# A change to a kernel

A Trainium2 kernel in Tile. Each change is traced through the code before it is run; then its result is given, and at the end why.

## The inputs

From the reference program:

~~~python
D_MODEL = 1024
BATCH = 1
SEQ = 512
DEPTH = 2
MIX_WIDTH = 2 * D_MODEL
SSD_WIDTH = D_MODEL
SSD_HEAD_DIM = 64
SSD_HEADS = SSD_WIDTH // SSD_HEAD_DIM
SSD_GROUPS = 4
SSD_STATE = 128
SSD_CHUNK = 128
CONV_WIDTH = 5
CONV_CH = SSD_WIDTH + 2 * SSD_GROUPS * SSD_STATE
S5_WIDTH = MIX_WIDTH - SSD_WIDTH
S5_GROUP_CH = 16
S5_GROUPS = S5_WIDTH // S5_GROUP_CH
S5_STATE = 64
D_FF = 4 * D_MODEL
IN_PROJ = SSD_WIDTH + CONV_CH + 2 * SSD_HEADS + S5_WIDTH
DEEPNORM_ALPHA = (2 * DEPTH) ** 0.25
DEEPNORM_BETA = (8 * DEPTH) ** -0.25
NORM_EPS = 1e-5
kernel_name = 'hybrid_ssd_s5_deepnorm_encoder'
_drawn_inputs = setup_inputs
def setup_inputs(seed: int = 0) -> dict:
    key = jax.random.key(seed)
    ks = jax.random.split(key, 32)
    f32 = jnp.float32
    nrm = lambda k, shape, s: jax.random.normal(k, shape, f32) * s
    L = DEPTH
    dt0 = jnp.exp(jax.random.uniform(ks[5], (L, 2, SSD_HEADS), f32, math.log(1e-3), math.log(1e-1)))
    n_idx = jnp.arange(S5_STATE, dtype=f32)
    return {
        'x': nrm(ks[0], (BATCH, SEQ, D_MODEL), 1.0),
        'ln_in_g': 1.0 + nrm(ks[1], (D_MODEL,), 0.02),
        'ln_in_b': nrm(ks[2], (D_MODEL,), 0.02),
        'w_in': nrm(ks[3], (L, D_MODEL, IN_PROJ), D_MODEL ** -0.5),
        'conv_w': nrm(ks[4], (L, CONV_WIDTH, CONV_CH), CONV_WIDTH ** -0.5),
        'conv_b': nrm(ks[6], (L, CONV_CH), 0.02),
        'dt_bias': dt0 + jnp.log(-jnp.expm1(-dt0)),
        'a_log': jnp.log(jax.random.uniform(ks[7], (L, 2, SSD_HEADS), f32, 1.0, 16.0)),
        'ssd_d': 1.0 + nrm(ks[8], (L, SSD_HEADS), 0.1),
        'ssd_norm_w': 1.0 + nrm(ks[9], (L, SSD_WIDTH), 0.02),
        's5_a_re': -0.5 + nrm(ks[10], (L, 2, S5_GROUPS, S5_STATE), 0.01),
        's5_a_im': jnp.pi * n_idx + nrm(ks[11], (L, 2, S5_GROUPS, S5_STATE), 0.01),
        's5_log_step': jax.random.uniform(ks[12], (L, 2, S5_GROUPS), f32, math.log(1e-3), math.log(1e-1)),
        's5_b_re': nrm(ks[13], (L, S5_GROUPS, S5_STATE, S5_GROUP_CH), (2 * S5_GROUP_CH) ** -0.5),
        's5_b_im': nrm(ks[14], (L, S5_GROUPS, S5_STATE, S5_GROUP_CH), (2 * S5_GROUP_CH) ** -0.5),
        's5_c_re': nrm(ks[15], (L, 2, S5_GROUPS, S5_GROUP_CH, S5_STATE), 0.5),
        's5_c_im': nrm(ks[16], (L, 2, S5_GROUPS, S5_GROUP_CH, S5_STATE), 0.5),
        's5_d': nrm(ks[17], (L, S5_WIDTH), 0.5),
        'w_glu': nrm(ks[18], (L, S5_WIDTH, S5_WIDTH), S5_WIDTH ** -0.5),
        'b_glu': nrm(ks[19], (L, S5_WIDTH), 0.02),
        's5_norm_w': 1.0 + nrm(ks[20], (L, S5_WIDTH), 0.02),
        'w_out': nrm(ks[21], (L, MIX_WIDTH, D_MODEL), MIX_WIDTH ** -0.5 * DEEPNORM_BETA),
        'ln1_g': 1.0 + nrm(ks[22], (L, D_MODEL), 0.02),
        'ln1_b': nrm(ks[23], (L, D_MODEL), 0.02),
        'w_mlp1': nrm(ks[24], (L, D_MODEL, D_FF), D_MODEL ** -0.5),
        'w_mlp2': nrm(ks[25], (L, D_FF, D_MODEL), D_FF ** -0.5 * DEEPNORM_BETA),
        'ln2_g': 1.0 + nrm(ks[26], (L, D_MODEL), 0.02),
        'ln2_b': nrm(ks[27], (L, D_MODEL), 0.02),
    }
def setup_inputs(seed=0):
    import zlib
    import numpy as np
    out = dict(_drawn_inputs(seed))
    spreads = {}
    factors = {'conv_b': 5.097,
     'ssd_d': 3.274,
     'ssd_norm_w': 7.838,
     's5_a_re': 8.0,
     'b_glu': 8.0,
     's5_norm_w': 8.0}
    for name, (base, spread) in spreads.items():
        noise = np.random.default_rng([zlib.crc32(name.encode()), seed]).standard_normal(out[name].shape)
        drawn = base * np.exp(spread * noise) if base else spread * noise
        out[name] = __import__('jax').numpy.asarray(drawn.astype(out[name].dtype))
    for name, factor in factors.items():
        out[name] = (out[name] * factor).astype(out[name].dtype)
    return out
~~~

## The kernel

This version passes the check below. Parts that the changes do not touch are left out, as marked.

~~~python
import math
from contextlib import ExitStack
import numpy as np
import concourse.bass as bass
import concourse.tile as tile
from concourse import mybir
from concourse._compat import with_exitstack
F32 = mybir.dt.float32
F32R = mybir.dt.float32r
I32 = mybir.dt.int32
AF = mybir.ActivationFunctionType
ALU = mybir.AluOpType
PSUM = mybir.MemoryType.PSUM if hasattr(mybir, "MemoryType") else bass.MemoryType.PSUM
DRAM = bass.MemoryType.DRAM
D = 1024
TC = dict(schedule_with_timeline_sim=True)
T = 512
L = 2
ALPHA = (2 * L) ** 0.25
EPS = 1e-5
LOG2E = 1.4426950408889634
MAGIC = 12582912.0
# ... lines 23 to 27 left out
CST = {"id": (0, 128), "U": (128, 256), "Lo": (256, 384), "mf": (384, 896), "mb": (896, 1408),
       "i16": (1408, 1424), "isf": (1424, 1425), "isb": (1425, 1426), "ones": (1426, 1554)}
NCST = 1554
SP = {"cw": (0, 80), "cb": (80, 96), "dtb": (96, 97), "alog": (97, 98), "D": (98, 106), "nw": (106, 114),
      "s5d": (114, 122), "bglu": (122, 130), "s5nw": (130, 138), "are": (138, 202), "aim": (202, 266),
      "lst": (266, 330)}
NSP = 330
@with_exitstack
def kernel_body(ctx: ExitStack, tc: tile.TileContext, A, out, depth=L, dbg=None):
    nc = tc.nc
    V, G, S, PE = nc.vector, nc.gpsimd, nc.scalar, nc.tensor
    dbg = dbg or {}
    def dump(name, ap):
        if name in dbg:
            nc.sync.dma_start(dbg[name], ap)
    per = ctx.enter_context(tc.tile_pool(name="per", bufs=1))
    wp = ctx.enter_context(tc.tile_pool(name="wp", bufs=3))
    ps = ctx.enter_context(tc.tile_pool(name="ps", bufs=1, space=bass.MemoryType.PSUM))
    dr = ctx.enter_context(tc.tile_pool(name="dr", bufs=1, space=DRAM))
    NB = {"mm": 3, "ss": 2, "s5": 3}
    def psum(tag, name, cols=512):
        return ps.tile([128, cols], F32, tag=tag, name=name, bufs=NB[tag], padded_shape=[128, 512])
    cst = per.tile([128, NCST], F32, tag="cst", name="cst")
    def C(n):
        a, b = CST[n]
        return cst[:, a:b]
    mhalf = per.tile([128, 4], F32, tag="mhalf", name="mhalf")
    G.memset(mhalf, -0.5)
    ident = C("id")
    def wunit(src, e=None):
        e = e or V
        raw = wp.tile([128, 1024], F32, tag="raw", name="raw", bufs=3)
        nc.sync.dma_start(raw, src)
        hi = wp.tile([128, 1024], F32R, tag="whi", name="whi")
        lo = wp.tile([128, 1024], F32R, tag="wlo", name="wlo")
        with tc.high_priority():
            S.activation(hi, raw, AF.Copy)
            e.tensor_tensor(lo, raw, hi.bitcast(F32), op=ALU.subtract)
        return hi, lo
    def mm3(o, sh, sl, mh, ml, first, last):
        PE.matmul(o, lhsT=sh, rhs=mh, start=first, stop=False)
        PE.matmul(o, lhsT=sh, rhs=ml, start=False, stop=False)
        PE.matmul(o, lhsT=sl, rhs=mh, start=False, stop=last)
    def new_hT():
        hi = per.tile([128, 8, T], F32R, tag="hThi", name="hThi")
        lo = per.tile([128, 8, T], F32R, tag="hTlo", name="hTlo")
        return hi, lo
    def proj_mms(o, w, act, t0, t1):
        for k in range(8):
            ks = slice(k * 128, (k + 1) * 128)
            mm3(o[:, t0:t1], w[0][:, ks], w[1][:, ks], act[k][0][:, t0:t1], act[k][1][:, t0:t1], k == 0, k == 7)
    def proj_tile(src, act, tag, name, e=None):
        w = wunit(src, e)
        o = psum(tag, name)
        proj_mms(o, w, act, 0, T)
        return o
    def proj_halves(srcs, act, tag, name):
        ws = [wunit(x) for x in srcs]
        os_ = [psum(tag, name) for _ in srcs]
        for hf in range(2):
            for w, o in zip(ws, os_):
                proj_mms(o, w, act, hf * 256, hf * 256 + 256)
        return os_
    def layer_norm(pool, h, t, gb, hT):
        x = h[t]
        st = pool.tile([128, 2, 6], F32, tag="st", name="st", bufs=2)
        for i in range(2):
            V.bn_stats(out=st[:, i], in_=x[:, i * 512:(i + 1) * 512])
        mv = pool.tile([128, 2], F32, tag="mv", name="mv", bufs=2)
        V.bn_aggr(out=mv, in_=st)
        ve = pool.tile([128, 1], F32, tag="ve", name="ve", bufs=2)
        V.tensor_scalar(ve, mv[:, 1:2], EPS, None, op0=ALU.add)
        rs = pool.tile([128, 1], F32, tag="rs", name="rs", bufs=2)
        G.tensor_tensor(rs, ve, mhalf[:, 0:1], op=ALU.pow)
        V.scalar_tensor_tensor(x, x, mv[:, 0:1], gb[:, 0], op0=ALU.subtract, op1=ALU.mult)
        V.scalar_tensor_tensor(x, x, rs, gb[:, 1], op0=ALU.mult, op1=ALU.add)
        if hT is None:
            return
        for q in range(2):
            p = psum("ss", "lnT")
            for k in range(4):
                kk = 4 * q + k
                PE.transpose(p[:, k * 128:(k + 1) * 128], x[:, kk * 128:(kk + 1) * 128], ident)
            pv = p.rearrange("p (k t) -> p k t", k=4)
            hi = hT[0][:, 4 * q:4 * q + 4, t * 128:(t + 1) * 128]
            lo = hT[1][:, 4 * q:4 * q + 4, t * 128:(t + 1) * 128]
            S.activation(hi, pv, AF.Copy)
            V.tensor_tensor(lo, pv, hi.bitcast(F32), op=ALU.subtract)
        S.activation(x, x, AF.Copy, scale=ALPHA)
    def load_gb(pool, i):
        gb = pool.tile([128, 2, D], F32, tag="gb", name="gb", bufs=1)
        nc.sync.dma_start(gb, A["ln"][i:i + 1].to_broadcast([128, 2, D]))
        return gb
    def acts(hT):
        return [(hT[0][:, k], hT[1][:, k]) for k in range(8)]
    def aexp(pool, e, o, x, n):
        def t(nm, dt=F32):
            return pool.tile([128, n], dt, tag="ae_" + nm, name="ae_" + nm, bufs=1)
# ... lines 126 to 135 left out
        V.scalar_tensor_tensor(o, q, 1.0, ii.bitcast(F32), op0=ALU.add, op1=ALU.mult)
    def params(l, pool):
        sp = per.tile([128, NSP], F32, tag="sp", name="sp", bufs=2)
        nc.sync.dma_start(sp, A["sp"][l])
        def P_(n, i=None):
            a, b = SP[n]
            return sp[:, a:b] if i is None else sp[:, a + i:a + i + 1]
        def t(nm, n=64):
            return pool.tile([128, n], F32, tag="pp_" + nm, name="pp_" + nm, bufs=1)
# ... lines 145 to 149 left out
        Acol = per.tile([128, 1], F32, tag="Acol", name="Acol", bufs=2)
# ... lines 151 to 153 left out
        V.tensor_tensor(x, P_("are"), step, op=ALU.mult)
# ... lines 155 to 167 left out
        pw = per.tile([128, 2, 2, 9, 32], F32, tag="pw", name="pw", bufs=1)
# ... lines 169 to 173 left out
        ta = pool.tile([128, 2, 4, 32], F32, tag="pp_ta", name="pp_ta", bufs=1)
        for m in (1, 2, 4):
            for dd in range(2):
# ... lines 177 to 179 left out
                orr, oi = pw[:, 0, dd, m + 1:2 * m + 1], pw[:, 1, dd, m + 1:2 * m + 1]
                t1, t2 = ta[:, 0, 0:m], ta[:, 1, 0:m]
                V.tensor_tensor(t1, ar, br, op=ALU.mult)
                V.tensor_tensor(t2, ai, bi, op=ALU.mult)
                V.tensor_tensor(orr, t1, t2, op=ALU.subtract)
                V.tensor_tensor(t1, ar, bi, op=ALU.mult)
                V.tensor_tensor(t2, ai, br, op=ALU.mult)
                V.tensor_tensor(oi, t1, t2, op=ALU.add)
        l8 = per.tile([128, 2, 2, 64], F32, tag="l8", name="l8", bufs=1)
        v4 = lambda a: a.rearrange("p (d q) -> p d q", d=2)
        for i in range(2):
            V.tensor_copy(v4(l8[:, 0, i]), pw[:, 0, :, 8])
        V.tensor_scalar(v4(l8[:, 1, 0]), pw[:, 1, :, 8], -1.0, None, op0=ALU.mult)
        V.tensor_copy(v4(l8[:, 1, 1]), pw[:, 1, :, 8])
        co = per.tile([128, 2, 64], F32, tag="co", name="co", bufs=1)
        den, nr, t1 = t("den"), t("nr"), t("t1")
        V.tensor_tensor(den, P_("are"), P_("are"), op=ALU.mult)
        V.tensor_tensor(t1, P_("aim"), P_("aim"), op=ALU.mult)
        V.tensor_tensor(den, den, t1, op=ALU.add)
        V.reciprocal(out=den, in_=den)
        V.tensor_scalar(v2(nr), pw[:, 0, :, 1], -1.0, None, op0=ALU.add)
        li = pw[:, 1, :, 1]
        V.tensor_tensor(co[:, 0], nr, P_("are"), op=ALU.mult)
# ... lines 203 to 205 left out
        V.tensor_tensor(v2(co[:, 1]), li, v2(P_("are")), op=ALU.mult)
# ... lines 207 to 209 left out
        pd = dr.tile([2, 2, 8, 32, 128], F32, tag="pd", name="pd", bufs=2)
        for ri in range(2):
# ... lines 212 to 217 left out
            rows = pool.tile([128, 4, 128], F32, tag="pp_rows", name="pp_rows", bufs=1)
# ... lines 219 to 223 left out
    def dt_prep(l, pool, hT, prm):
        wd = pool.tile([128, 8, 32], F32, tag="wd", name="wd", bufs=1)
# ... lines 226 to 234 left out
        def t(nm, n=128):
            return pool.tile([128, n], F32, tag="dt_" + nm, name="dt_" + nm, bufs=1)
# ... lines 237 to 239 left out
        S.activation(e, e, AF.Exp, scale=-1.0)
        V.tensor_scalar(z, e, 2.0, None, op0=ALU.add)
        V.reciprocal(out=z, in_=z)
        V.tensor_tensor(z, z, e, op=ALU.mult)
        V.tensor_tensor(z2, z, z, op=ALU.mult)
# ... lines 245 to 247 left out
        V.scalar_tensor_tensor(q, q, 1.0, z, op0=ALU.add, op1=ALU.mult)
        V.tensor_scalar(v, v, 0.0, None, op0=ALU.max)
        V.scalar_tensor_tensor(dt, q, 2.0, v, op0=ALU.mult, op1=ALU.add)
        a = z2
        V.tensor_scalar(a, dt, prm["A"], None, op0=ALU.mult)
# ... lines 253 to 266 left out
        V.tensor_tensor(dec, dec, dt, op=ALU.mult)
        ad = dr.tile([16, 2, 2, 4, 128], F32, tag="ad", name="ad", bufs=2)
# ... lines 269 to 275 left out
        V.tensor_scalar(tb, one, tot, None, op0=ALU.mult)
        PE.matmul(p[:, 256:384], lhsT=tb, rhs=ident, start=True, stop=True)
        fac = per.tile([128, 3, 4, 2, 16], F32, tag="fac", name="fac", bufs=1)
        S.activation(fac.rearrange("p a c d h -> p (a c d h)"), p[:, 0:384], AF.Copy)
        return dict(ad=ad, dtT=fac[:, 0], dec=fac[:, 1], tot=fac[:, 2])
    def s5_u(pool, o, Ud, m):
        us = per.tile([128, 8, 64], F32, tag="us", name="us", bufs=1)
        S.activation(us, o.rearrange("p (c j) -> p j c", j=8)[:, ::-1], AF.Copy)
        nc.scalar.dma_start(Ud[:, m].rearrange("j p c -> p j c"), us)
    def s5_loadU(pool, Ud, m0, n, bufs):
        U = pool.tile([128, 8 * n, 64], F32, tag="U", name="U", bufs=bufs)
        for j in range(8):
            nc.sync.dma_start(U[16 * j:16 * j + 16], Ud[j, m0:m0 + n].rearrange("m (g h) c -> h (m g) c", h=16))
        return U
    def s5_v(l, pool, prm, U, XV, m):
        B = pool.tile([128, 2, 512], F32, tag="Bv", name="Bv", bufs=1)
        nc.sync.dma_start(B.rearrange("p r c -> p (r c)"),
                          A["bb"][l, m].unsqueeze(0).to_broadcast([8, 16, 1024]))
        for dd in range(2):
            P = pool.tile([128, 2, 512], F32, tag="Pv", name="Pv", bufs=3)
# ... lines 296 to 298 left out
            W = pool.tile([128, 2, 512], F32, tag="Wv", name="Wv", bufs=2)
            t1 = pool.tile([128, 512], F32, tag="tv%d" % dd, name="tv", bufs=1)
# ... lines 301 to 304 left out
            if dd:
                t1 = pool.tile([128, 512], F32, tag="tv0", name="tv", bufs=1)
            V.tensor_tensor(W[:, 1], P[:, 0], B[:, 1], op=ALU.mult)
            V.tensor_tensor(t1, P[:, 1], B[:, 0], op=ALU.mult)
            V.tensor_tensor(W[:, 1], W[:, 1], t1, op=ALU.add)
            p = psum("s5", "v_ps")
            pv = p.rearrange("p (r q c) -> p r q c", r=2, q=4)
            for q in range(4):
                for ri in range(2):
                    for a in range(2):
                        g = 2 * q + a
                        u = U[:, 8 * (m % 4) + g]
                        if dd:
                            u = u[:, ::-1]
                        PE.matmul(pv[64 * a:64 * a + 64, ri, q], lhsT=W[:, ri, g * 64:(g + 1) * 64], rhs=u,
                                  start=True, stop=True, tile_position=(0, 64 * a))
            S.activation(XV[:, :, dd, 4 * m:4 * m + 4, 1:64], pv[:, :, :, 0:63], AF.Copy)
    def s5_scan(pool, prm, XV):
        l8 = prm["l8"]
        X = XV.rearrange("p r d q c -> p r (d q) c")
        for k in range(1, 63):
            t1 = pool.tile([128, 2, 64], F32, tag="sc1", name="sc1", bufs=1)
            t2 = pool.tile([128, 2, 64], F32, tag="sc2", name="sc2", bufs=1)
            V.tensor_tensor(t1, X[:, :, :, k], l8[:, 0], op=ALU.mult)
            V.tensor_tensor(t2, X[:, ::-1, :, k], l8[:, 1], op=ALU.mult)
            V.tensor_tensor(t1, t1, t2, op=ALU.add)
            V.tensor_tensor(X[:, :, :, k + 1], X[:, :, :, k + 1], t1, op=ALU.add)
    def s5_w(l, wy, pool, prm, KKd, m):
        P_, pw, co = prm["P"], prm["pw"], prm["co"]
        cb_ = wy.tile([128, 512], F32, tag="cb", name="cb", bufs=1)
        nc.sync.dma_start(cb_, A["cb"][l, m])
        cc = cb_[:, 0:256].rearrange("p (r d q h) -> p r d q h", r=2, d=2, q=4)
        bt = cb_[:, 256:512].rearrange("p (r q c) -> p r q c", r=2, q=4)
        cp = wy.tile([128, 2, 2, 4, 16], F32, tag="cp", name="cp", bufs=1)
        t1 = wy.tile([128, 2, 4, 16], F32, tag="tc1", name="tc1", bufs=1)
        t2 = wy.tile([128, 2, 4, 16], F32, tag="tc2", name="tc2", bufs=1)
        def cob(ri):
            return co[:, ri].rearrange("p (d q) -> p d q", d=2)[:, :, 4 * m:4 * m + 4].unsqueeze(3).to_broadcast(
                [128, 2, 4, 16])
        V.tensor_tensor(t1, cc[:, 0], cob(0), op=ALU.mult)
        V.tensor_tensor(t2, cc[:, 1], cob(1), op=ALU.mult)
        V.tensor_tensor(cp[:, 0], t1, t2, op=ALU.subtract)
        V.tensor_tensor(t1, cc[:, 0], cob(1), op=ALU.mult)
        V.tensor_tensor(t2, cc[:, 1], cob(0), op=ALU.mult)
        V.scalar_tensor_tensor(cp[:, 1], t1, -1.0, t2, op0=ALU.mult, op1=ALU.subtract)
        W = {}
        for dd in range(2):
            w = wy.tile([128, 2, 4, 8, 16], F32, tag="Wy", name="Wy", bufs=8)
            W[dd] = w
            def pb(ri):
                a = pw[:, ri, dd, 1:9, 4 * m:4 * m + 4].rearrange("p k q -> p q k")
                if dd:
                    a = a[:, :, ::-1]
                return a.unsqueeze(3).to_broadcast([128, 4, 8, 16])
            def cpb(i):
                return cp[:, i, dd].unsqueeze(2).to_broadcast([128, 4, 8, 16])
            t1 = wy.tile([128, 4, 8, 16], F32, tag="tw%d" % dd, name="tw", bufs=1)
            e = G if dd else V
            e.tensor_tensor(w[:, 0], cpb(0), pb(0), op=ALU.mult)
            e.tensor_tensor(t1, cpb(1), pb(1), op=ALU.mult)
            e.tensor_tensor(w[:, 0], w[:, 0], t1, op=ALU.add)
            e.tensor_tensor(w[:, 1], cpb(1), pb(0), op=ALU.mult)
            e.tensor_tensor(t1, cpb(0), pb(1), op=ALU.mult)
            e.tensor_tensor(w[:, 1], w[:, 1], t1, op=ALU.subtract)
        p = psum("s5", "kk_ps")
        for dd in range(2):
            for ri in range(2):
                for q in range(4):
                    PE.matmul(p[32 * q:32 * q + 32, 128 * dd:128 * dd + 128], lhsT=bt[:, ri, q],
                              rhs=W[dd][:, ri, q].rearrange("p i h -> p (i h)"),
                              start=(ri == 0), stop=(ri == 1), tile_position=(0, 32 * q))
        for dd in range(2):
            for ri in range(2):
                for q in range(4):
                    PE.matmul(p[32 * q:32 * q + 32, 256:272], lhsT=bt[:, ri, q], rhs=cp[:, ri, dd, q],
                              start=(dd == 0 and ri == 0), stop=(dd == 1 and ri == 1), tile_position=(0, 32 * q))
        kk = pool.tile([128, 240], F32, tag="kk", name="kk", bufs=2)
        V.scalar_tensor_tensor(kk[:, 112:128], C("i16"), P_("s5d", m), p[:, 256:272], op0=ALU.mult, op1=ALU.add)
        S.activation(kk[:, 0:112], p[:, 144:256], AF.Copy)
        S.activation(kk[:, 128:240], p[:, 0:112], AF.Copy)
        nc.scalar.dma_start(KKd[128 * m:128 * m + 128], kk)
        return W
    def s5_y(pool, Ud, XV, Gd, KKd, m, W):
        U = s5_loadU(pool, Ud, m, 2, 2)
        Gt = pool.tile([128, 16, 128], F32, tag="Gt", name="Gt", bufs=1)
        for j in range(8):
            nc.sync.dma_start(Gt[16 * j:16 * j + 16],
                              KKd[128 * m:128 * m + 256, 16 * j:16 * j + 128].rearrange("(g h) f -> h g f", h=16))
        gs = pool.tile([128, 8, 2, 64], F32, tag="gs", name="gs", bufs=2)
        for x in range(2):
            ya = psum("s5", "y_a")
            yb = psum("s5", "y_b")
            yv = [ya[:, 0:256].rearrange("p (q c) -> p q c", q=4), yb[:, 0:256].rearrange("p (q c) -> p q c", q=4)]
            for q in range(4):
                for a in range(2):
                    g = 8 * x + 2 * q + a
                    PE.matmul(yv[a][:, q], lhsT=Gt[:, g], rhs=U[:, g], start=True, stop=False)
                for dd in range(2):
                    for ri in range(2):
                        for a in range(2):
                            xs = XV[64 * a:64 * a + 64, ri, dd, 4 * (m + x) + q, 0:64]
                            if dd:
                                xs = xs[:, ::-1]
                            PE.matmul(yv[a][:, q],
                                      lhsT=W[m + x][dd][64 * a:64 * a + 64, ri, q].rearrange("p i h -> p (i h)"),
                                      rhs=xs, start=False, stop=(dd == 1 and ri == 1), tile_position=(64 * a, 0))
            for a in range(2):
                S.activation(gs[:, 4 * x:4 * x + 4, a], yv[a], AF.Gelu_apprx_tanh)
        for i in range(8):
            nc.scalar.dma_start(Gd[128 * m:128 * m + 256, i].rearrange("(g h) c -> h g c", h=16),
                                gs[16 * i:16 * i + 16].rearrange("p q a c -> p (q a) c"))
    def conv_tile(l, pool, act, prm, ti):
        P_ = prm["P"]
        o = proj_tile(A["wi"][l, ti], act, "mm", "xbc_ps", G)
        a = pool.tile([128, T], F32, tag="xbc", name="xbc", bufs=4)
        cw = P_("cw")
        wk = [cw[:, 5 * ti + k:5 * ti + k + 1] for k in range(5)]
        S.activation(a, o, AF.Identity, bias=P_("cb", ti), scale=wk[2])
        V.scalar_tensor_tensor(a[:, 1:], o[:, :T - 1], wk[1], a[:, 1:], op0=ALU.mult, op1=ALU.add)
        V.scalar_tensor_tensor(a[:, :T - 1], o[:, 1:], wk[3], a[:, :T - 1], op0=ALU.mult, op1=ALU.add)
        V.scalar_tensor_tensor(a[:, 2:], o[:, :T - 2], wk[0], a[:, 2:], op0=ALU.mult, op1=ALU.add)
        V.scalar_tensor_tensor(a[:, :T - 2], o[:, 2:], wk[4], a[:, :T - 2], op0=ALU.mult, op1=ALU.add)
        S.activation(a, a, AF.Silu)
        return a
    def to_rows(pool, src, tag, bufs):
        p = psum("s5", tag + "_ps")
        for c in range(4):
            PE.transpose(p[:, c * 128:(c + 1) * 128], src[:, c * 128:(c + 1) * 128], ident)
        o = pool.tile([128, 4, 128], F32, tag=tag, name=tag, bufs=bufs)
        S.activation(o, p.rearrange("p (c n) -> p c n", c=4), AF.Copy)
        return o
    def ssd_group(l, pool, act, prm, dtp, g, yd, ssq):
        P_ = prm["P"]
        BT = conv_tile(l, pool, act, prm, 8 + g)
        CT = conv_tile(l, pool, act, prm, 12 + g)
        B = to_rows(pool, BT, "Brow", 1)
        p = psum("s5", "cb_ps")
        for c in range(4):
            s = slice(c * 128, (c + 1) * 128)
            PE.matmul(p[:, s], lhsT=BT[:, s], rhs=CT[:, s], start=True, stop=True)
        CB = []
        for nm in ("U", "Lo"):
            t = pool.tile([128, 4, 128], F32, tag="CB" + nm, name="CB" + nm, bufs=1)
# ... lines 448 to 450 left out
        for j in range(2):
            ct = 2 * g + j
            xT = conv_tile(l, pool, act, prm, ct)
            X = to_rows(pool, xT, "Xrow", 1)
            St = []
            for dd in range(2):
                c0 = dd
                xd = pool.tile([128, 3, 2, 64], F32, tag="xd", name="xd", bufs=1)
# ... lines 459 to 461 left out
                sp_ = psum("s5", "st_ps")
                for i in range(3):
                    PE.matmul(sp_[:, i * 128:(i + 1) * 128], lhsT=B[:, c0 + i],
                              rhs=xd[:, i].rearrange("p h q -> p (h q)"), start=True, stop=True)
                s_ = pool.tile([128, 3, 128], F32, tag="S", name="S", bufs=3)
                order = [0, 1, 2] if dd == 0 else [2, 1, 0]
                S.activation(s_[:, order[0]], sp_[:, order[0] * 128:order[0] * 128 + 128], AF.Copy)
                for a_, b_ in ((order[0], order[1]), (order[1], order[2])):
                    for h in range(2):
                        V.scalar_tensor_tensor(
# ... lines 472 to 476 left out
            for h in range(2):
                hh = 2 * ct + h
                E = pool.tile([128, T], F32, tag="E", name="E", bufs=2)
                E2 = pool.tile([128, T], F32, tag="tmp", name="E2", bufs=3)
                abe = pool.tile([128, 2, 2, T], F32, tag="ab", name="ab", bufs=2)
# ... lines 482 to 488 left out
                w = pool.tile([128, 4, 128], F32, tag="w", name="w", bufs=1)
                w2 = pool.tile([128, 4, 128], F32, tag="tmp", name="w2", bufs=3)
# ... lines 491 to 509 left out
            V.scalar_tensor_tensor(y, xT, P_("D", ct), yp, op0=ALU.mult, op1=ALU.add)
            zp = proj_tile(A["wi"][l, 24 + ct], act, "mm", "z_ps", G)
            z = pool.tile([128, T], F32, tag="tmp", name="z", bufs=3)
# ... lines 513 to 520 left out
    def rms_col(ssq, name):
        p = psum("mm", "rms_ps", 4)
        for t in range(4):
            PE.matmul(p[:, t:t + 1], lhsT=ssq[:, t * 128:(t + 1) * 128], rhs=C("ones")[:, 0:1], start=True, stop=True)
        r = per.tile([128, 4], F32, tag="r_" + name, name="r_" + name, bufs=1)
        V.tensor_scalar(r, p[:, 0:4], 1.0 / D, EPS, op0=ALU.mult, op1=ALU.add)
        G.tensor_tensor(r, r, mhalf, op=ALU.pow)
        return r
    PT = ["mm", "mm", "mm", "ss"]
    def rows_proj(units, act, evac, last_done=None):
        for n in range(2):
            o = [psum(PT[t], "rp%d" % t) for t in range(4)]
# ... lines 533 to 544 left out
    def pool_(name, **kw):
        return tc.tile_pool(name=name, bufs=1, reuse_waits="tile", **kw)
    def h_tiles(pool):
        return [pool.tile([128, D], F32, tag="h%d" % t, name="h%d" % t, bufs=1) for t in range(4)]
    hd = dr.tile([4, 128, D], F32, tag="hd", name="hd", bufs=1)
    hT = new_hT()
    with pool_("ini") as pool:
# ... lines 552 to 556 left out
        for t in range(4):
            layer_norm(pool, h, t, gb, hT)
            nc.sync.dma_start(hd[t], h[t])
        prm = params(0, pool)
    for l in range(depth):
        act = acts(hT)
        P_ = prm["P"]
        Ud = dr.tile([8, 8, 128, 64], F32, tag="Ud", name="Ud", bufs=2)
        Gd = dr.tile([D, 8, 64], F32, tag="Gd", name="Gd", bufs=2)
        KKd = dr.tile([D, 240], F32, tag="KKd", name="KKd", bufs=2)
        yd = dr.tile([8, 128, T], F32, tag="yd", name="yd", bufs=2)
        with pool_("xv%d" % l) as xvp:
            XV = xvp.tile([128, 2, 2, 32, 64], F32, tag="XV", name="XV", bufs=1)
            G.memset(XV[:, :, :, :, 0:1], 0.0)
            ssq = per.tile([128, T], F32, tag="ssq", name="ssq", bufs=1)
            os_ = proj_halves([A["wi"][l, 16 + m] for m in range(3)], act, "mm", "u_ps")
            with pool_("dt%d" % l, side="right") as pool:
                dtp = dt_prep(l, pool, hT, prm)
            vgg = pool_("vg%d" % l, side="right")
            vg = vgg.__enter__()
            for m in range(8):
                o = os_[m] if m < 3 else proj_tile(A["wi"][l, 16 + m], act, "mm", "u_ps")
                s5_u(vg, o, Ud, m)
            for m in range(8):
                if m % 4 == 0:
                    U = s5_loadU(vg, Ud, m, 4, 1)
                s5_v(l, vg, prm, U, XV, m)
            s5_scan(per, prm, XV)
            with pool_("sd%d" % l) as pool:
                for g in range(4):
                    ssd_group(l, pool, act, prm, dtp, g, yd, ssq)
            vgg.__exit__(None, None, None)
            hpg = pool_("hp%d" % l, side="right")
            h = h_tiles(hpg.__enter__())
            for t in range(4):
                nc.sync.dma_start(h[t], hd[t])
            with pool_("sy%d" % l) as pool:
                W = {}
                for m in range(0, 10, 2):
                    for x in range(2):
                        if m < 8:
                            W[m + x] = s5_w(l, pool, pool, prm, KKd, m + x)
                    if m:
                        s5_y(pool, Ud, XV, Gd, KKd, m - 2, W)
                r1 = rms_col(ssq, "ssd")
                yT = new_hT()
                for k in range(8):
                    y = pool.tile([128, T], F32, tag="yl", name="yl", bufs=2)
                    nc.sync.dma_start(y, yd[k])
                    S.activation(yT[0][:, k], y, AF.Copy, scale=P_("nw", k))
                    V.scalar_tensor_tensor(yT[1][:, k], y, P_("nw", k), yT[0][:, k].bitcast(F32), op0=ALU.mult,
                                           op1=ALU.subtract)
                def ev_ssd(t, n, o):
                    hs = h[t][:, n * 512:(n + 1) * 512]
                    V.scalar_tensor_tensor(hs, o, r1[:, t:t + 1], hs, op0=ALU.mult, op1=ALU.add)
                rows_proj(A["wo"][l, 0], acts(yT), ev_ssd)
        with pool_("mo%d" % l) as pool:
            gT = []
            for k in range(8):
                gr = pool.tile([128, T], F32, tag="gr", name="gr", bufs=2)
                nc.sync.dma_start(gr, Gd[128 * k:128 * k + 128].rearrange("p i c -> p (i c)"))
                gh = pool.tile([128, T], F32R, tag="ahi", name="ahi", bufs=9)
                gl = pool.tile([128, T], F32R, tag="alo", name="alo", bufs=9)
                S.activation(gh, gr, AF.Copy)
                V.tensor_tensor(gl, gr, gh.bitcast(F32), op=ALU.subtract)
                gT.append((gh, gl))
            ssq = per.tile([128, T], F32, tag="ssq", name="ssq", bufs=1)
            vT = []
            for m in range(8):
                o = proj_tile(A["wg"][l, m], gT, "s5", "glu_ps")
                gr = pool.tile([128, T], F32, tag="gr", name="gr", bufs=2)
                nc.sync.dma_start(gr, Gd[128 * m:128 * m + 128].rearrange("p i c -> p (i c)"))
                sg = pool.tile([128, T], F32, tag="sg", name="sg", bufs=2)
                S.activation(sg, o, AF.Sigmoid, bias=P_("bglu", m))
                v = pool.tile([128, T], F32, tag="v", name="v", bufs=2)
                V.tensor_tensor(v.rearrange("p (c i) -> p i c", i=8), gr.rearrange("p (i c) -> p i c", i=8),
                                sg.rearrange("p (i c) -> p i c", i=8), op=ALU.mult)
                vh = pool.tile([128, T], F32R, tag="vhi", name="vhi", bufs=8)
                vl = pool.tile([128, T], F32R, tag="vlo", name="vlo", bufs=8)
                S.activation(vh, v, AF.Copy, scale=P_("s5nw", m))
                V.scalar_tensor_tensor(vl, v, P_("s5nw", m), vh.bitcast(F32), op0=ALU.mult, op1=ALU.subtract)
                S.activation(sg, v, AF.Square)
                if m == 0:
                    G.tensor_copy(ssq, sg)
# ... lines 641 to 646 left out
            def ev_s5(t, n, o):
                hs = h[t][:, n * 512:(n + 1) * 512]
                V.scalar_tensor_tensor(hs, o, r2[:, t:t + 1], hs, op0=ALU.mult, op1=ALU.add)
                if n == 1:
                    layer_norm(pool, h, t, gb, hT)
            rows_proj(A["wo"][l, 1], vT, ev_s5)
            act = acts(hT)
            gb = load_gb(pool, 2 + 2 * l)
            final = l == depth - 1
            hT = None if final else new_hT()
            def mlp_up(q):
                hid = []
                if q == 0:
                    os_ = proj_halves([A["w1"][l, m] for m in range(3)], act, "s5", "up_ps")
                for m in range(8):
                    o = os_[m] if q == 0 and m < 3 else proj_tile(A["w1"][l, 8 * q + m], act, "s5", "up_ps")
                    r = pool.tile([128, T], F32, tag="sg", name="hr", bufs=2)
                    S.activation(r, o, AF.Relu)
                    G.tensor_tensor(r, r, r, op=ALU.mult)
                    hh = pool.tile([128, T], F32R, tag="ahi", name="ahi", bufs=9)
                    hl = pool.tile([128, T], F32R, tag="alo", name="alo", bufs=9)
                    S.activation(hh, r, AF.Copy)
                    V.tensor_tensor(hl, r, hh.bitcast(F32), op=ALU.subtract)
                    hid.append((hh, hl))
                return hid
            for q in range(4):
                hid = mlp_up(q)
                def ev(t, n, o, q=q):
                    hs = h[t][:, n * 512:(n + 1) * 512]
                    V.tensor_tensor(hs, hs, o, op=ALU.add)
                    if q == 3 and n == 1:
                        layer_norm(pool, h, t, gb, hT)
                        if final:
                            nc.sync.dma_start(out[t * 128:(t + 1) * 128], h[t])
                        else:
                            nc.sync.dma_start(hd[t], h[t])
# ... lines 683 to 686 left out
def prepare(inp):
    f = lambda n: np.asarray(inp[n])
    o = {}
    o["x"] = f("x").reshape(T, D)
    def stat(w):
        l, k, n = w.shape
        return w.reshape(l, 8, 128, n // 128, 128).transpose(0, 3, 2, 1, 4).reshape(l, n // 128, 128, 1024)
    w = f("w_in")
    wx = stat(w[:, :, 1024:3072])
    wu = stat(w[:, :, 3104:])
    wz = stat(w[:, :, :1024])
    o["wi"] = np.concatenate([wx, wu, wz], axis=1)
    o["wd"] = w[:, :, 3072:3104].reshape(L, 8, 128, 32).transpose(0, 2, 1, 3)
    o["wg"] = stat(f("w_glu"))
    o["w1"] = stat(f("w_mlp1"))
    def mov(w):
        l, k, n = w.shape
        q = k // 1024
        return w.reshape(l, q, 4, 2, 128, 2, 512).transpose(0, 1, 5, 2, 4, 3, 6).reshape(l, q, 2, 4, 128, 1024)
    o["wo"] = mov(f("w_out"))
    o["w2"] = mov(f("w_mlp2"))
    o["ln"] = np.stack([np.stack([f("ln_in_g"), f("ln_in_b")])]
                       + [np.stack([f("ln%d_g" % i)[l], f("ln%d_b" % i)[l]]) for l in range(L) for i in (1, 2)])
    sp = np.zeros((L, 128, NSP), np.float32)
    def put(n, a):
        s, e = SP[n]
        sp[:, :, s:e] = a
    put("cw", f("conv_w").reshape(L, 5, 16, 128).transpose(0, 3, 2, 1).reshape(L, 128, 80))
    put("cb", f("conv_b").reshape(L, 16, 128).transpose(0, 2, 1))
    rows = lambda a: np.tile(a.reshape(L, 1, 32), (1, 4, 1)).reshape(L, 128, 1)
    put("dtb", rows(f("dt_bias")))
    put("alog", rows(f("a_log")))
    put("D", np.repeat(f("ssd_d"), 64, axis=1).reshape(L, 8, 128).transpose(0, 2, 1))
    col = lambda a: a.reshape(L, 8, 128).transpose(0, 2, 1)
    put("nw", col(f("ssd_norm_w")))
    put("s5d", col(f("s5_d")))
    put("bglu", col(f("b_glu")))
    put("s5nw", col(f("s5_norm_w")))
    ap = lambda a: a.reshape(L, 2, 32, 2, 64).transpose(0, 3, 4, 1, 2).reshape(L, 128, 64)
    put("are", ap(f("s5_a_re")))
    put("aim", ap(f("s5_a_im")))
    put("lst", ap(np.broadcast_to(f("s5_log_step")[..., None], (L, 2, 64, 64))))
    o["sp"] = sp
    cc = np.stack([f("s5_c_re"), f("s5_c_im")], 1)
    cc = cc.reshape(L, 2, 2, 8, 4, 2, 16, 64).transpose(0, 3, 5, 7, 1, 2, 4, 6).reshape(L, 8, 128, 256)
    bb = np.stack([f("s5_b_re"), f("s5_b_im")], 1)
    o["bb"] = bb.transpose(0, 4, 1, 2, 3).reshape(L, 16, 2, 8, 512).transpose(0, 3, 1, 2, 4).reshape(L, 8, 16, 1024)
# ... lines 734 to 741 left out
    def cput(n, a):
        i, j = CST[n]
        c[:, i:j] = a
# ... lines 745 to 747 left out
    cput("mf", np.tile(t > s, (1, 4)))
    cput("mb", np.tile(t < s, (1, 4)))
# ... lines 750 to 757 left out
def kernel(**inputs):
    import concourse.bacc as _bacc
    from concourse.bass_utils import run_bass_kernel_spmd as _run
    arrays = prepare(inputs)
    nc = _bacc.Bacc("TRN2", target_bir_lowering=False, num_devices=1)
    A = {n: nc.dram_tensor("in_" + n, a.shape, mybir.dt.from_np(a.dtype), kind="ExternalInput").ap()
         for n, a in arrays.items()}
    out = nc.dram_tensor("out_0_dram", (T, D), F32, kind="ExternalOutput").ap()
    with tile.TileContext(nc) as tc:
        kernel_body(tc, A, out)
    r = _run(nc, [{"in_" + n: a for n, a in arrays.items()}], core_ids=[0])
    return r.results[0]["out_0_dram"].reshape(1, T, D)
~~~

## The check

Each version is built for the chip and then run in the instruction-level simulator with its race detector on. The run must end, and the outputs must be finite and agree with the reference within bounds. A version can fail by a data race, a semaphore race, a deadlock, NaN or inf, wrong values, a read of memory that it has not written, or a refusal by the build. The simulator fills memory that was never written with NaN and refuses most reads of bytes that still belong to an earlier tile. Tile gives a tile its slot at its first write; tiles of one tag take their slots in the order in which the code first writes them, while other ready work may be reordered; a deadlock over slots is found when the kernel is built.

## Change 1, to the kernel above

~~~diff
--- before.py
+++ after.py
@@ -44,7 +44,7 @@
     wp = ctx.enter_context(tc.tile_pool(name="wp", bufs=3))
     ps = ctx.enter_context(tc.tile_pool(name="ps", bufs=1, space=bass.MemoryType.PSUM))
     dr = ctx.enter_context(tc.tile_pool(name="dr", bufs=1, space=DRAM))
-    NB = {"mm": 3, "ss": 2, "s5": 3}
+    NB = {"mm": 3, "ss": 1, "sm": 2, "s5": 2}
     def psum(tag, name, cols=512):
         return ps.tile([128, cols], F32, tag=tag, name=name, bufs=NB[tag], padded_shape=[128, 512])
     cst = per.tile([128, NCST], F32, tag="cst", name="cst")
@@ -104,7 +104,7 @@
         if hT is None:
             return
         for q in range(2):
-            p = psum("ss", "lnT")
+            p = psum("sm", "lnT")
             for k in range(4):
                 kk = 4 * q + k
                 PE.transpose(p[:, k * 128:(k + 1) * 128], x[:, kk * 128:(kk + 1) * 128], ident)
@@ -349,7 +349,7 @@
         V.scalar_tensor_tensor(cp[:, 1], t1, -1.0, t2, op0=ALU.mult, op1=ALU.subtract)
         W = {}
         for dd in range(2):
-            w = wy.tile([128, 2, 4, 8, 16], F32, tag="Wy", name="Wy", bufs=8)
+            w = wy.tile([128, 2, 4, 8, 16], F32, tag="Wy", name="Wy", bufs=6)
             W[dd] = w
             def pb(ri):
                 a = pw[:, ri, dd, 1:9, 4 * m:4 * m + 4].rearrange("p k q -> p q k")
@@ -384,35 +384,34 @@
         S.activation(kk[:, 128:240], p[:, 0:112], AF.Copy)
         nc.scalar.dma_start(KKd[128 * m:128 * m + 128], kk)
         return W
-    def s5_y(pool, Ud, XV, Gd, KKd, m, W):
-        U = s5_loadU(pool, Ud, m, 2, 2)
+    def s5_y(pool, Ud, XV, gF, KKd, m, W):
+        U = s5_loadU(pool, Ud, m, 2, 1)
         Gt = pool.tile([128, 16, 128], F32, tag="Gt", name="Gt", bufs=1)
         for j in range(8):
             nc.sync.dma_start(Gt[16 * j:16 * j + 16],
                               KKd[128 * m:128 * m + 256, 16 * j:16 * j + 128].rearrange("(g h) f -> h g f", h=16))
-        gs = pool.tile([128, 8, 2, 64], F32, tag="gs", name="gs", bufs=2)
+        gs = pool.tile([128, 8, 8, 16], F32, tag="gs", name="gs", bufs=1)
         for x in range(2):
-            ya = psum("s5", "y_a")
-            yb = psum("s5", "y_b")
-            yv = [ya[:, 0:256].rearrange("p (q c) -> p q c", q=4), yb[:, 0:256].rearrange("p (q c) -> p q c", q=4)]
+            y = psum("s5", "y5")
+            yv = y.rearrange("p (q f) -> p q f", q=4)
             for q in range(4):
                 for a in range(2):
                     g = 8 * x + 2 * q + a
-                    PE.matmul(yv[a][:, q], lhsT=Gt[:, g], rhs=U[:, g], start=True, stop=False)
+                    PE.matmul(yv[64 * a:64 * a + 64, q], lhsT=U[:, g], rhs=Gt[:, g], start=True, stop=False,
+                              tile_position=(0, 64 * a))
                 for dd in range(2):
                     for ri in range(2):
                         for a in range(2):
-                            xs = XV[64 * a:64 * a + 64, ri, dd, 4 * (m + x) + q, 0:64]
-                            if dd:
-                                xs = xs[:, ::-1]
-                            PE.matmul(yv[a][:, q],
-                                      lhsT=W[m + x][dd][64 * a:64 * a + 64, ri, q].rearrange("p i h -> p (i h)"),
-                                      rhs=xs, start=False, stop=(dd == 1 and ri == 1), tile_position=(64 * a, 0))
-            for a in range(2):
-                S.activation(gs[:, 4 * x:4 * x + 4, a], yv[a], AF.Gelu_apprx_tanh)
-        for i in range(8):
-            nc.scalar.dma_start(Gd[128 * m:128 * m + 256, i].rearrange("(g h) c -> h g c", h=16),
-                                gs[16 * i:16 * i + 16].rearrange("p q a c -> p (q a) c"))
+                            PE.matmul(yv[64 * a:64 * a + 64, q], lhsT=XV[64 * a:64 * a + 64, ri, dd, 4 * (m + x) + q, 0:64],
+                                      rhs=W[m + x][dd][64 * a:64 * a + 64, ri, q].rearrange("p i h -> p (i h)"),
+                                      start=False, stop=(dd == 1 and ri == 1), tile_position=(64 * a, 64 * a))
+            S.activation(gs[:, :, 4 * x:4 * x + 4].rearrange("p i q h -> p q i h"),
+                         y.rearrange("p (q i h) -> p q i h", q=4, i=8), AF.Gelu_apprx_tanh)
+        for ih in range(2):
+            p = psum("s5", "gT_ps")
+            for i in range(4):
+                PE.transpose(p[:, i * 128:(i + 1) * 128], gs[:, 4 * ih + i].rearrange("p q h -> p (q h)"), ident)
+            S.activation(gF[:, 4 * ih:4 * ih + 4], p.rearrange("p (i a c) -> p i a c", i=4, a=2), AF.Copy)
     def conv_tile(l, pool, act, prm, ti):
         P_ = prm["P"]
         o = proj_tile(A["wi"][l, ti], act, "mm", "xbc_ps", G)
@@ -427,7 +426,7 @@
         S.activation(a, a, AF.Silu)
         return a
     def to_rows(pool, src, tag, bufs):
-        p = psum("s5", tag + "_ps")
+        p = psum("sm", tag + "_ps")
         for c in range(4):
             PE.transpose(p[:, c * 128:(c + 1) * 128], src[:, c * 128:(c + 1) * 128], ident)
         o = pool.tile([128, 4, 128], F32, tag=tag, name=tag, bufs=bufs)
@@ -438,7 +437,7 @@
         BT = conv_tile(l, pool, act, prm, 8 + g)
         CT = conv_tile(l, pool, act, prm, 12 + g)
         B = to_rows(pool, BT, "Brow", 1)
-        p = psum("s5", "cb_ps")
+        p = psum("sm", "cb_ps")
         for c in range(4):
             s = slice(c * 128, (c + 1) * 128)
             PE.matmul(p[:, s], lhsT=BT[:, s], rhs=CT[:, s], start=True, stop=True)
@@ -459,7 +458,7 @@
                 G.tensor_tensor(xd, X[:, c0:c0 + 3].rearrange("p c (h q) -> p c h q", h=2),
                                 dtp["dec"][:, c0:c0 + 3, dd, 2 * ct:2 * ct + 2].unsqueeze(3).to_broadcast([128, 3, 2, 64]),
                                 op=ALU.mult)
-                sp_ = psum("s5", "st_ps")
+                sp_ = psum("sm", "st_ps")
                 for i in range(3):
                     PE.matmul(sp_[:, i * 128:(i + 1) * 128], lhsT=B[:, c0 + i],
                               rhs=xd[:, i].rearrange("p h q -> p (h q)"), start=True, stop=True)
@@ -562,7 +561,6 @@
         act = acts(hT)
         P_ = prm["P"]
         Ud = dr.tile([8, 8, 128, 64], F32, tag="Ud", name="Ud", bufs=2)
-        Gd = dr.tile([D, 8, 64], F32, tag="Gd", name="Gd", bufs=2)
         KKd = dr.tile([D, 240], F32, tag="KKd", name="KKd", bufs=2)
         yd = dr.tile([8, 128, T], F32, tag="yd", name="yd", bufs=2)
         with pool_("xv%d" % l) as xvp:
@@ -587,7 +585,9 @@
                     ssd_group(l, pool, act, prm, dtp, g, yd, ssq)
             vgg.__exit__(None, None, None)
             hpg = pool_("hp%d" % l, side="right")
-            h = h_tiles(hpg.__enter__())
+            hp = hpg.__enter__()
+            h = h_tiles(hp)
+            gF = [hp.tile([128, 8, 2, 64], F32, tag="gF%d" % b, name="gF%d" % b, bufs=1) for b in range(4)]
             for t in range(4):
                 nc.sync.dma_start(h[t], hd[t])
             with pool_("sy%d" % l) as pool:
@@ -597,7 +597,7 @@
                         if m < 8:
                             W[m + x] = s5_w(l, pool, pool, prm, KKd, m + x)
                     if m:
-                        s5_y(pool, Ud, XV, Gd, KKd, m - 2, W)
+                        s5_y(pool, Ud, XV, gF[m // 2 - 1], KKd, m - 2, W)
                 r1 = rms_col(ssq, "ssd")
                 yT = new_hT()
                 for k in range(8):
@@ -613,23 +613,21 @@
         with pool_("mo%d" % l) as pool:
             gT = []
             for k in range(8):
-                gr = pool.tile([128, T], F32, tag="gr", name="gr", bufs=2)
-                nc.sync.dma_start(gr, Gd[128 * k:128 * k + 128].rearrange("p i c -> p (i c)"))
-                gh = pool.tile([128, T], F32R, tag="ahi", name="ahi", bufs=9)
-                gl = pool.tile([128, T], F32R, tag="alo", name="alo", bufs=9)
-                S.activation(gh, gr, AF.Copy)
-                V.tensor_tensor(gl, gr, gh.bitcast(F32), op=ALU.subtract)
+                gr = gF[k // 2][:, :, k % 2]
+                gh = pool.tile([128, T], F32R, tag="ahi", name="ahi", bufs=8)
+                gl = pool.tile([128, T], F32R, tag="alo", name="alo", bufs=8)
+                ghv, glv = (x.rearrange("p (i c) -> p i c", i=8) for x in (gh, gl))
+                S.activation(ghv, gr, AF.Copy)
+                V.tensor_tensor(glv, gr, ghv.bitcast(F32), op=ALU.subtract)
                 gT.append((gh, gl))
             ssq = per.tile([128, T], F32, tag="ssq", name="ssq", bufs=1)
             vT = []
             for m in range(8):
                 o = proj_tile(A["wg"][l, m], gT, "s5", "glu_ps")
-                gr = pool.tile([128, T], F32, tag="gr", name="gr", bufs=2)
-                nc.sync.dma_start(gr, Gd[128 * m:128 * m + 128].rearrange("p i c -> p (i c)"))
-                sg = pool.tile([128, T], F32, tag="sg", name="sg", bufs=2)
+                sg = pool.tile([128, T], F32, tag="sg", name="sg", bufs=3)
                 S.activation(sg, o, AF.Sigmoid, bias=P_("bglu", m))
-                v = pool.tile([128, T], F32, tag="v", name="v", bufs=2)
-                V.tensor_tensor(v.rearrange("p (c i) -> p i c", i=8), gr.rearrange("p (i c) -> p i c", i=8),
+                v = pool.tile([128, T], F32, tag="sg", name="v", bufs=3)
+                V.tensor_tensor(v.rearrange("p (c i) -> p i c", i=8), gF[m // 2][:, :, m % 2],
                                 sg.rearrange("p (i c) -> p i c", i=8), op=ALU.mult)
                 vh = pool.tile([128, T], F32R, tag="vhi", name="vhi", bufs=8)
                 vl = pool.tile([128, T], F32R, tag="vlo", name="vlo", bufs=8)
@@ -657,14 +655,14 @@
             def mlp_up(q):
                 hid = []
                 if q == 0:
-                    os_ = proj_halves([A["w1"][l, m] for m in range(3)], act, "s5", "up_ps")
+                    os_ = proj_halves([A["w1"][l, m] for m in range(2)], act, "s5", "up_ps")
                 for m in range(8):
-                    o = os_[m] if q == 0 and m < 3 else proj_tile(A["w1"][l, 8 * q + m], act, "s5", "up_ps")
-                    r = pool.tile([128, T], F32, tag="sg", name="hr", bufs=2)
+                    o = os_[m] if q == 0 and m < 2 else proj_tile(A["w1"][l, 8 * q + m], act, "s5", "up_ps")
+                    r = pool.tile([128, T], F32, tag="sg", name="hr", bufs=3)
                     S.activation(r, o, AF.Relu)
                     G.tensor_tensor(r, r, r, op=ALU.mult)
-                    hh = pool.tile([128, T], F32R, tag="ahi", name="ahi", bufs=9)
-                    hl = pool.tile([128, T], F32R, tag="alo", name="alo", bufs=9)
+                    hh = pool.tile([128, T], F32R, tag="ahi", name="ahi", bufs=8)
+                    hl = pool.tile([128, T], F32R, tag="alo", name="alo", bufs=8)
                     S.activation(hh, r, AF.Copy)
                     V.tensor_tensor(hl, r, hh.bitcast(F32), op=ALU.subtract)
                     hid.append((hh, hl))
@@ -697,13 +695,16 @@
     wz = stat(w[:, :, :1024])
     o["wi"] = np.concatenate([wx, wu, wz], axis=1)
     o["wd"] = w[:, :, 3072:3104].reshape(L, 8, 128, 32).transpose(0, 2, 1, 3)
-    o["wg"] = stat(f("w_glu"))
+    b_, a_, q_, h_ = np.meshgrid(np.arange(4), np.arange(2), np.arange(8), np.arange(16), indexing="ij")
+    pm = (16 * (2 * (8 * b_ + q_) + a_) + h_).reshape(-1)
+    o["wg"] = stat(f("w_glu")[:, pm][:, :, pm])
     o["w1"] = stat(f("w_mlp1"))
     def mov(w):
         l, k, n = w.shape
         q = k // 1024
         return w.reshape(l, q, 4, 2, 128, 2, 512).transpose(0, 1, 5, 2, 4, 3, 6).reshape(l, q, 2, 4, 128, 1024)
-    o["wo"] = mov(f("w_out"))
+    wo = f("w_out")
+    o["wo"] = mov(np.concatenate([wo[:, :D], wo[:, D:][:, pm]], axis=1))
     o["w2"] = mov(f("w_mlp2"))
     o["ln"] = np.stack([np.stack([f("ln_in_g"), f("ln_in_b")])]
                        + [np.stack([f("ln%d_g" % i)[l], f("ln%d_b" % i)[l]]) for l in range(L) for i in (1, 2)])
@@ -720,8 +721,8 @@
     col = lambda a: a.reshape(L, 8, 128).transpose(0, 2, 1)
     put("nw", col(f("ssd_norm_w")))
     put("s5d", col(f("s5_d")))
-    put("bglu", col(f("b_glu")))
-    put("s5nw", col(f("s5_norm_w")))
+    put("bglu", col(f("b_glu")[:, pm]))
+    put("s5nw", col(f("s5_norm_w")[:, pm]))
     ap = lambda a: a.reshape(L, 2, 32, 2, 64).transpose(0, 3, 4, 1, 2).reshape(L, 128, 64)
     put("are", ap(f("s5_a_re")))
     put("aim", ap(f("s5_a_im")))
~~~

### Trace

1. Hunks in diff order.
- `NB`: "ss" 2→1, new "sm" 2, "s5" 3→2. With "mm" 3 the total is 8 banks.
- `layer_norm`: `lnT` moves to "sm".
- `s5_w`: tag "Wy" goes from 8 slots to 6.
- `s5_y`: `U` gets 1 slot. `gs` becomes [128,8,8,16] with 1 slot. One bank `y5` replaces `y_a`/`y_b`. The operands swap roles, so the output is [64a.., (i h)]. `XV` becomes stationary, and transposes into `gT_ps` fill `gF`.
- `to_rows`, `cb_ps`, `st_ps`: moved to "sm".
- `Gd` goes away. Four `gF` tiles are added in the "hp" pool.
- The GLU part reads `gF`. "ahi"/"alo" get 8 slots. `v` joins tag "sg" with 3 slots.
- `mlp_up`: `proj_halves` opens 2 tiles instead of 3.
- `prepare`: `pm` permutes `w_glu`, the lower half of `w_out`, `b_glu` and `s5_norm_w`.

2. PSUM tags. In the printed lines "s5" is now used by `v_ps`, `kk_ps`, `y5`, `gT_ps`, `glu_ps` and `up_ps`. `proj_halves` opens `range(2)` "s5" tiles at once, which fits 2 slots, and the loop takes `os_[m]` for m < 2. `rows_proj` opens `PT = ["mm", "mm", "mm", "ss"]`, which is 3+1. While `layer_norm` runs inside `ev_s5`, `lnT` draws on "sm", not on the tag `rows_proj` holds. Parts of `ssd_group` and `dt_prep` that may use "ss" are left out, so nothing is concluded about them.

3. Permutation. In `s5_y` for pair b = m/2, row (a, c) and column (q', h) with q' = 4x+q hold channel group 2(8b+q')+a. After the transpose, the partition is 16q'+h and `gF[:, i, a, c]` keeps a in the free dimension. Then k = 2b+a is read as `gF[k // 2][:, :, k % 2]`. `pm` orders b, a, q, h with value `16 * (2 * (8 * b_ + q_) + a_) + h_`. For b=1, a=1, q=2, h=3 it gives 16·21+3 = 339, and the kernel side gives group 2·(8+2)+1 = 21. Rows and columns of `w_glu`, the bias, the norm weight and the second half of `w_out` carry the same order. `s5d` is used in `s5_w` before the reordering and stays in natural order. Consistent.

4. New operand shapes. `lhsT=U[:, g]` is [128,64] and `rhs=Gt[:, g]` is [128,128], so the output is 64×128 at partitions 64a. Four q columns of 128 fill 512 fp32, one bank. The gelu reads [128,4,8,16] and writes a view of `gs` of the same dimensions. Each `gT_ps` holds 4×128 columns, viewed as (i=4, a=2, c=64). Shapes agree, and all PSUM reads are on ScalarE.

5. Accumulation in `y5`. For q=0 the a=0 group clears quadrants 0-1 and the a=1 group clears quadrants 2-3. The eight `XV` matmuls then add into their own columns. The q=1 start clears the bank's bits again, but q=0 is complete and its data stay. The Trainium skill's PSUM page says `first_mm` clears bits and not data, so the four groups are intact. Row tiles (0,0) and (64,64) share the bank but write different quadrants. The measured collision on that page is per bank × quadrant, although AWS's wording there forbids different row tiles in one bank at the same time. This is a small doubt, not a fault shown.

6. Is the order of chunks in the backward direction kept? `s5_v` for `dd` uses `u = u[:, ::-1]`, so pv column k is chunk 63−k. It is stored by `XV[:, :, dd, 4 * m:4 * m + 4, 1:64] = pv[..., 0:63]`, and the scan runs upward. Index k therefore holds the state entering chunk 63−k. The old reader had `if dd: xs = xs[:, ::-1]`. The new one has `lhsT=XV[64 * a:64 * a + 64, ri, dd, 4 * (m + x) + q, 0:64]` for both directions. Output row c=0 needs index 63 but reads index 0, which is the memset zero. Row c=63 needs index 0 but reads index 63. `U[:, g]` is in natural order, so the two terms of the sum no longer belong to the same chunk. Any run that reaches the outputs gives finite wrong values.

7. "Wy" with 6 slots. Each `s5_w` call writes two Wy tiles, one per dd. The loop `for m in range(0, 10, 2)` first calls `s5_w` for m and m+1, then `if m: s5_y(..., m - 2, W)`.
- m=0: `s5_w(0)` takes tiles 1, 2 and `s5_w(1)` takes 3, 4. No `s5_y` runs.
- m=2: `s5_w(2)` takes 5, 6, so all six slots are held. `s5_w(3)` needs tile 7, while tiles 1-4 are still to be read by `s5_y` for pair 0, which comes later in the code.

With 8 slots, tiles 7 and 8 fitted, and tile 9 at m=4 waited on an `s5_y` already earlier in the code.

8. Can `s5_y(0)` overtake `s5_w(3)` and free a slot? Its `KKd` rows 0–255 come from `s5_w(0)` and `s5_w(1)`, and `U` and `Gt` have free slots, so the loads can go. Its matmuls write `y = psum("s5", "y5")`. `s5_w(3)` also takes `p = psum("s5", "kk_ps")`, earlier in the code. Tiles of one tag are first written in code order, so `y5` cannot be first written before that `kk_ps`. The first write of that `kk_ps` is the matmul with `rhs=W[dd][:, ri, q]` at dd=0, which is tile 7.

The cycle is: tile 7 waits for the slot of tile 1; tile 1 is released after the reads in `s5_y(0)`, x=0; those matmuls write `y5`; `y5` waits behind `kk_ps(3)`; `kk_ps(3)` reads tile 7. None of its members depends on a left-out line, and a third "s5" bank would not break it, since the order within the tag does.

9. Remaining slots. In the GLU loop `sg` and `v` alternate in a 3-slot tag. At trip m, `v` takes the slot of `sg` or `v` from m−1, whose readers are all earlier in the code. "ahi" at 8: `mlp_up(q)` tile m waits on the readers of the same tile of the previous group, which are traced before it. The `gs` and `U` single slots wait on earlier `s5_y` work only. `gF` is written by `s5_y` before the "mo" pool reads it, and all four are filled by m=8.

10. Weighing. Two faults stand. The cycle of steps 7–8 holds on every schedule and is met while the kernel is being built, in layer 0 at m=2. The missing reversal of step 6 would give wrong values but needs a run. The row-tile doubt of step 5 also needs a run. The forecast is therefore a deadlock over slots at build time, with wrong values as the next candidate if the scheduler could order the tiles otherwise.

Verdict before the run: it deadlocks (chance of passing: 3 in 100).

### Result

The version deadlocked.

~~~text
DeadlockException: Deadlock detected!
Tile pw_6738 (needed by I-6739, InstMemset from kernel.py::169) is waiting for a slot of tag 'pw' (without tag= or offset=, a tile's tag is its name) of pool 'per' (bufs=1); all of that tag's slots are held by pw_259.
Tile Wy_3691 (needed by I-3693, InstTensorTensor from kernel.py::363) is waiting for a slot of tag 'Wy' (without tag= or offset=, a tile's tag is its name) of pool 'sy0' (bufs=6); all of that tag's slots are held by Wy_3496, Wy_3504, Wy_3561, Wy_3569, Wy_3626, Wy_3634.
Tile cb_3860 (needed by I-3861, InstDMACopy from kernel.py::335) is waiting for a slot of tag 'cb' (without tag= or offset=, a tile's tag is its name) of pool 'sy0' (bufs=1); all of that tag's slots are held by cb_3680.
Tile U_3990 (needed by I-3991, InstDMACopy from kernel.py::288) is waiting for a slot of tag 'U' (without tag= or offset=, a tile's tag is its name) of pool 'sy0' (bufs=1); all of that tag's slots are held by U_3745.
Tile whi_4926 (needed by I-4928, InstActivation from kernel.py::64) is waiting for a slot of tag 'whi' (without tag= or offset=, a tile's tag is its name) of pool 'wp' (bufs=3); all of that tag's slots are held by whi_4803, whi_4844, whi_4885.
Tile raw_5047 (needed by I-5048, InstDMACopy from kernel.py::60) is waiting for a slot of tag 'raw' (without tag= or offset=, a tile's tag is its name) of pool 'wp' (bufs=3); all of that tag's slots are held by raw_4924, raw_4965, raw_5006.
If the tiles on a line above must be live at the same time, raise bufs= for their tag or give some of them another tag.
  line 767, in kernel: with tile.TileContext(nc) as tc:
~~~

## Trying a fix

Steps 7 and 8 found it: Wy_3691 is the seventh tile, the six from Wy_3496 to Wy_3634 hold `bufs=6`, and `s5_y(0)` stands behind `s5_w(3)`. A repair must put that release first without more space. Step 6's missing reversal is mended too.

~~~diff
--- before.py
+++ after.py
@@ -403,5 +403,8 @@
                     for ri in range(2):
                         for a in range(2):
-                            PE.matmul(yv[64 * a:64 * a + 64, q], lhsT=XV[64 * a:64 * a + 64, ri, dd, 4 * (m + x) + q, 0:64],
+                            xs = XV[64 * a:64 * a + 64, ri, dd, 4 * (m + x) + q, 0:64]
+                            if dd:
+                                xs = xs[:, ::-1]
+                            PE.matmul(yv[64 * a:64 * a + 64, q], lhsT=xs,
                                       rhs=W[m + x][dd][64 * a:64 * a + 64, ri, q].rearrange("p i h -> p (i h)"),
                                       start=False, stop=(dd == 1 and ri == 1), tile_position=(64 * a, 64 * a))
@@ -597,6 +600,6 @@
                         if m < 8:
                             W[m + x] = s5_w(l, pool, pool, prm, KKd, m + x)
-                    if m:
-                        s5_y(pool, Ud, XV, gF[m // 2 - 1], KKd, m - 2, W)
+                        if m and x == 0:
+                            s5_y(pool, Ud, XV, gF[m // 2 - 1], KKd, m - 2, W)
                 r1 = rms_col(ssq, "ssd")
                 yT = new_hT()
~~~

At most three `s5_w` results, six Wy tiles, are live before `s5_y(m - 2)`, which frees four before the seventh is asked for. `kk_ps` of `s5_w(3)` now follows `y5`, so the cycle is gone and no space is added. The backward rows meet their own chunks again. New is a negative step on a stationary operand; `s5_v` shows one only on a moving operand. Left-out users of "ss" and the row tiles sharing `y5` remain smaller risks. Chance of passing: 83 in 100.

The patched version was refused by the build.

~~~text
AssertionError: matmul: the stationary operand (lhsT) lowers to [[8192, 64], [-1, 64]], whose free dimension has a negative step; the compiler back end reads the stationary operand back to front, so lhsT cannot be reversed (the compiler back end: "RHS AP cannot have negative stride")
  line 771, in kernel: kernel_body(tc, A, out)
  line 603, in kernel_body: s5_y(pool, Ud, XV, gF[m // 2 - 1], KKd, m - 2, W)
  line 408, in s5_y: PE.matmul(yv[64 * a:64 * a + 64, q], lhsT=xs,
~~~

### A second try, on top of the first

The run does not judge the new loop order: the build stopped while `s5_y` was traced, before slots were given out. The first patch fell short in its reversal. For `dd` = 1, `xs = xs[:, ::-1]` became `lhsT`, so the free dimension is [-1, 64], and a stationary operand may not step backwards. The old code reversed `rhs`; change 1 made `XV` stationary. Reversing `W` or `Gt` cannot help, since the chunk is the output row, set by lhsT's column. A repair must supply the backward states in ascending chunk order. Turning the scan round would split its joint steps over both directions. A reversed VectorE copy is smaller: [128, 2, 4, 64] is 512 floats, exactly tag "tw1" with [128, 4, 8, 16], so it needs no new space.

~~~diff
--- before.py
+++ after.py
@@ -393,4 +393,6 @@
         gs = pool.tile([128, 8, 8, 16], F32, tag="gs", name="gs", bufs=1)
         for x in range(2):
+            xr = pool.tile([128, 2, 4, 64], F32, tag="tw1", name="xr", bufs=1)
+            V.tensor_copy(xr, XV[:, :, 1, 4 * (m + x):4 * (m + x) + 4, ::-1])
             y = psum("s5", "y5")
             yv = y.rearrange("p (q f) -> p q f", q=4)
@@ -405,5 +407,5 @@
                             xs = XV[64 * a:64 * a + 64, ri, dd, 4 * (m + x) + q, 0:64]
                             if dd:
-                                xs = xs[:, ::-1]
+                                xs = xr[64 * a:64 * a + 64, ri, q]
                             PE.matmul(yv[64 * a:64 * a + 64, q], lhsT=xs,
                                       rhs=W[m + x][dd][64 * a:64 * a + 64, ri, q].rearrange("p i h -> p (i h)"),
~~~

Both stationary slices now step forwards, and `xr` column c holds index 63−c, so the sums match by chunk. The one "tw1" slot passes from `s5_w` to the two `xr` tiles and on, each waiting only for readers earlier in the code. Wy still needs six slots. What stays open is the schedule, never reached by the last run, the space total of the pools, and the values through row tiles in one bank. Chance of passing: 84 in 100.

The patched version passed the check.

The pass confirms that the new order and both operand forms build and give right values together; no run tested the reversal alone, and the patched version was not run on a chip. The patch cures the fault. The second `s5_w` of a trip no longer stands ahead of `s5_y(m - 2)` in the code, and `xr` ties `s5_y` to scratch tag "tw1". "Turning the scan round would split its joint steps" is false: with both directions on one 128-long axis, one stepped slice reaches k and 127−k.

## Why change 1 failed

The deciding rule is the check's: tiles of one tag are first written in code order. So a reader that frees a slot is itself blocked if its output shares a tag with a tile that waits, in earlier code, on that slot. Before the change two spare Wy slots kept the cycle from closing.

The reversal has its own rule: moving it from `rhs` to `lhsT` is refused by the build, because a stationary operand may not have a negative step in its free dimension. Here both directions add into the same output rows, so the backward states must already stand in the order of those rows.

On a chip. The build stops while the instructions are being ordered, so no program exists and nothing reaches a chip.

The trace in hindsight. The forecast was right, by the right cause: steps 7 and 8 decided it. The message confirms the slots; the order within "s5" comes from the check's rule, not from the message.

Step 5 is false in one count: "the four groups are intact". `start=True` occurs for four q and two a, so `y5` holds eight groups, four per half of the partitions.

Step 6's lost reversal is real by the code, but no run showed its wrong values. The patched version restores it through `xr` and passes. The row tiles of step 5 passed the check, which leaves the chip open. The "ss" users in left-out lines, left open by step 2, passed with one slot.

To carry over. When a change lowers `bufs` of a tag, count the tiles first written before, in code order, the reader that frees the oldest one. Check also whether that reader's own output shares a tag with a tile that the blocked writer's consumer must write first. When operands swap roles, check that every reversal survives and is legal in its new role.
